# A change to a kernel

A Trainium2 kernel in Tile. Each change is traced through the code before it is run; then its result is given, and at the end why.

## The inputs

From the reference program:

~~~python
D_MODEL = 1024
BATCH = 1
SEQ = 256
DEPTH = 2
DEC_BATCH = 1
DEC_SEQ = 512
PAST_LEN = 128
EPS = 1e-6
NEG_INF = -1e30
Q_BLOCK = 128
CONV_CH = 256
CONV_WIDTH = 31
SGU_CH = 256
SGU_GROUPS = 4
SGU_CHUNK = 128
MLA_HEADS = 4
MLA_Q_RANK = 256
MLA_KV_RANK = 128
MLA_NOPE = 64
MLA_ROPE = 32
MLA_V = 64
MLA_THETA = 10000.0
DIL_GROUPS = ((128, 1), (512, 4), (2048, 16))
N_DIL = 3
DIL_HEADS = 4
DIL_HEAD_DIM = 64
ROPE_THETA = 500000.0
ROPE_DIMS = DIL_HEAD_DIM // 4
N_BRANCH = 4
D_FF = 2816
FFN_CONV_WIDTH = 3
N_A = 2 * CONV_CH
N_B = 2 * SGU_CH
N_C = MLA_Q_RANK + MLA_KV_RANK + MLA_ROPE
N_D = 3 * N_DIL * DIL_HEADS * DIL_HEAD_DIM
N_G = N_BRANCH * D_MODEL
N_IN = N_A + N_B + N_C + N_D + N_G
IN_SPLITS = (N_A, N_A + N_B, N_A + N_B + N_C, N_A + N_B + N_C + N_D)
kernel_name = 'hybrid_gated_encoder'
~~~

The reference program's inputs, by name, type and shape:

~~~text
x_prompt: float32 [1, 256, 1024]
x_sample: float32 [1, 512, 1024]
attn_norm: float32 [2, 1024]
w_in: float32 [2, 1024, 7840]
conv_w: float32 [2, 31, 256]
conv_b: float32 [2, 256]
conv_ln_g: float32 [2, 256]
conv_ln_b: float32 [2, 256]
conv_w_o: float32 [2, 256, 1024]
sgu_ln_g: float32 [2, 256]
sgu_ln_b: float32 [2, 256]
sgu_w_s: float32 [2, 4, 128, 128]
sgu_b_s: float32 [2, 4, 128]
sgu_w_o: float32 [2, 256, 1024]
mla_g_cq: float32 [2, 256]
mla_g_ckv: float32 [2, 128]
mla_w_uq: float32 [2, 256, 384]
mla_w_ukv: float32 [2, 128, 512]
mla_g_qn: float32 [2, 96]
mla_g_kn: float32 [2, 96]
mla_w_o: float32 [2, 256, 1024]
dil_g_qn: float32 [2, 64]
dil_g_kn: float32 [2, 64]
dil_w_o: float32 [2, 256, 1024]
w_out: float32 [2, 1024, 1024]
ffn_norm: float32 [2, 1024]
ffn_w_up: float32 [2, 1024, 5632]
ffn_conv_w: float32 [2, 3, 5632]
ffn_conv_b: float32 [2, 5632]
ffn_w_down: float32 [2, 2816, 1024]
~~~

## The kernel

This version passes the check below. Parts that the changes do not touch are left out, as marked.

~~~python
import math
from contextlib import ExitStack
import numpy as np
import concourse.bass as bass
import concourse.tile as tile
from concourse import mybir
F32 = mybir.dt.float32
F32R = mybir.dt.float32r
I32 = mybir.dt.int32
AF = mybir.ActivationFunctionType
ALU = mybir.AluOpType
AX = mybir.AxisListType
DEPTH = 2
EPS = 1e-6
BIG = 1e30
NS, NP = 512, 256
NT = NS + NP
# ... lines 18 to 24 stand in the diff
HC = {}
def _table(dst, items):
    o = 0
    for name, n in items:
        dst[name] = (o, n)
        o += n
    return o
N_MC = _table(MC, (("conv_w", 62), ("conv_b", 2), ("cln_g", 2), ("cln_b", 2), ("sgu_b", 4), ("gcq", 2), ("gckv", 1), ("mrow", 64), ("drow", 32), ("mcol", 2), ("dcol", 2)))
N_FC = _table(FC, (("an", 8), ("fn", 8), ("fw", 132), ("fb", 44)))
N_HC = _table(HC, (("ident", 128), ("qs", 1), ("m0", 256), ("m2s", 128), ("m1p", 128), ("m2p", 128),
                   ("dc0", 48), ("ds0", 48), ("dc1", 48), ("ds1", 48), ("mc", 96), ("ms", 96)))
N_HK = N_HC - 384
# ... lines 37 to 40 left out
def layer_units(i, l):
    w_in = i["w_in"][l]
    out = []
    def tok(w):
        for k in range(w.shape[0] // 128):
            out.append(w[128 * k:128 * k + 128])
# ... lines 47 to 88 left out
def host_consts():
# ... lines 90 to 104 left out
    dil = np.stack([4 * p, 4 * p + 1, 4 * p + 2, 4 * p + 3, 2 * p, 2 * p + 1], 1)
    for nm, pos in (("0", nat), ("1", dil)):
# ... lines 107 to 147 left out
class Net:
    WB = 11
    RB = 3
    NB = 24
    def __init__(self, ctx, tc, depth, widths, xin, wu, mcd, fcd, mud, hcd, out):
        self.tc, self.nc, self.depth, self.widths = tc, tc.nc, depth, widths
        self.xin, self.wu, self.mcd, self.fcd, self.mud, self.out = xin, wu, mcd, fcd, mud, out
        self.hcd = hcd
        def pool(name, **kw):
            return ctx.enter_context(tc.tile_pool(name=name, bufs=1, **kw))
        self.pc = pool("const")
        self.pw = pool("w")
        self.ph = pool("h")
# ... lines 161 to 163 left out
        self.now = 0.0
        self.fast, self.slow = [], []
        self.ui = self.pi = self.di = 0
        self.live = 0
# ... lines 168 to 170 left out
        self.nrm = {}
# ... lines 172 to 177 left out
    def f(self, name):
        o, n = FC[name]
        return self.fct[:, o:o + n]
    def nm(self, s):
        self.n += 1
        return f"{s}_{self.n}"
    def mm_ps(self):
        return self.pps.tile([128, 1024], F32, tag="mm", name=self.nm("mm"), bufs=2)
    def ps(self, shape=(128, 512)):
        return self.pps.tile(list(shape), F32, tag="ps", name=self.nm("ps"), bufs=4)
    def st(self, n):
        return self.pc.tile([128, n], F32, tag=f"st{(n + 7) // 8}", name=self.nm("st"), bufs=8)
    def b(self, shape=(128, NT), dt=F32):
        return self.ph.tile(list(shape), dt, tag="b", name=self.nm("b"), bufs=self.NB)
    def s(self, n=512):
        return self.pm.tile([128, n], F32, tag="s", name=self.nm("s"), bufs=self.ns)
    def q(self, us):
        self.now += us
        if self.lo_due:
            self.flush_lo()
        self.step(self.now)
    def step(self, t):
        for e in list(self.fast):
            while e[0] <= t:
                try:
                    e[0] = max(e[0], self.now - 2.0) + next(e[1])
                except StopIteration:
                    self.fast.remove(e)
                    break
        if self.slow and self.slow[0][0] <= t:
            e = self.slow[0]
            try:
                e[0] = max(e[0], self.now - 2.0) + next(e[1])
            except StopIteration:
                self.slow.pop(0)
                if self.slow:
                    self.slow[0][0] = self.now
    def go_fast(self, gen, delay=0.0):
        self.fast.append([self.now + delay, gen])
    def go(self, gen):
        e = [self.now, gen]
        self.slow.append(e)
        return e
    def drain(self, e=None):
        while (e in self.slow) if e is not None else (self.slow or self.fast):
# ... lines 223 to 232 stand in the diff
            self.live += 1
            n = self.widths[i % len(self.widths)]
            hi = self.pw.tile([128, n], F32R, tag="whi", name=self.nm("whi"), bufs=self.WB)
            nc.scalar.copy(hi, self.raws[i])
            self.lo_due.append((i, n, hi))
            if len(self.lo_due) > 1:
                self.flush_lo(1)
    def load_raw(self):
        total = self.depth * len(self.widths)
        while self.di < total and self.di < self.pi + self.RB - len(self.lo_due):
            nu = len(self.widths)
            n = self.widths[self.di % nu]
            raw = self.pw.tile([128, n], F32, tag="raw", name=self.nm("raw"), bufs=self.RB)
            self.nc.sync.dma_start(out=raw, in_=self.wu[self.di // nu, self.di % nu, :, 0:n])
            self.raws[self.di] = raw
            self.di += 1
    def flush_lo(self, keep=0):
        nc = self.nc
        while len(self.lo_due) > keep:
            i, n, hi = self.lo_due.pop(0)
            lo = self.pw.tile([128, n], F32R, tag="wlo", name=self.nm("wlo"), bufs=self.WB)
            nc.vector.tensor_sub(lo, self.raws.pop(i), hi.bitcast(F32))
            self.ready[i] = (hi, lo)
            self.load_raw()
    def unit(self):
        if self.ui not in self.ready:
            self.top_up()
            self.flush_lo()
        u = self.ready.pop(self.ui)
        self.ui += 1
        return u
    def release(self):
        self.live -= 1
        self.top_up()
    def split(self, hi, lo, src, scale=1.0):
        nc = self.nc
        if isinstance(scale, float) and scale == 1.0:
            nc.scalar.copy(hi, src)
            nc.vector.tensor_sub(lo, src, hi.bitcast(F32))
        else:
            nc.scalar.activation(hi, src, AF.Identity, scale=scale)
            nc.vector.scalar_tensor_tensor(lo, src, scale, hi.bitcast(F32), op0=ALU.mult, op1=ALU.subtract)
    def fm(self, segs, wts, xs, rel=0):
        nc = self.nc
        K = len(wts)
        us = 3 * sum(c1 - c0 for _, c0, c1 in segs) / 2400.0
        for k in range(K):
            wh, wl = wts[k]
            xh, xl = xs[k]
            for i, (w, x) in enumerate(((wh, xh), (wh, xl), (wl, xh))):
                for ap, c0, c1 in segs:
                    nc.tensor.matmul(ap, w, x[:, c0:c1], start=(k == 0 and i == 0), stop=(k == K - 1 and i == 2))
            if rel and k % rel == rel - 1:
                self.release()
            self.q(us)
    def fm_k(self, units):
# ... lines 289 to 362 stand in the diff
        nc = self.nc
        p = self.ps([128, 2, 128])
        for f in range(2):
            nc.tensor.transpose(p[:, f, :], src[:, 128 * f:128 * f + 128], self.ident)
        for f in range(2):
            self.split(b[f][0][:, 128 * t:128 * t + 128], b[f][1][:, 128 * t:128 * t + 128], p[:, f, :], scale)
    def rope_tables(self, dst, cos, sin, row, n, sc):
# ... lines 370 to 372 left out
        for i, tb in enumerate((cos, sin)):
# ... lines 374 to 377 left out
    def rope(self, r, tab, t, nt, n):
        nc = self.nc
        shp = [128, 2 * nt, 4, 2 * n]
        w = self.pm.tile(shp, F32, tag="rt", name=self.nm("rt"), bufs=1)
# ... lines 382 to 387 left out
    def pipe(self, jobs, w):
        n = len(jobs)
        for i in range(n + 2):
            for group in (((0, 0), (6, 2)), ((1, 0), (3, 1)), ((2, 0), (4, 1), (5, 2))):
                for f, back in group:
                    j = i - back - int(f == 6)
                    if 0 <= j < n:
                        jobs[j][f]()
                yield w / 3.0
        for j in (n - 1,):
# ... lines 398 to 423 stand in the diff
        ms = self.st(12)
        nc.vector.tensor_scalar(ms[:, 0:6], self.css[:, 0:6], 1.0 / 256, EPS, op0=ALU.mult, op1=ALU.add)
        nc.vector.tensor_scalar(ms[:, 6:12], self.css[:, 6:12], 1.0 / 128, EPS, op0=ALU.mult, op1=ALU.add)
        r = self.rsqrt(ms, 12)
        wuq, wuk = self.b(), self.b((128, 512))
        nc.sync.dma_start(out=wuq, in_=self.mud[self.l, :, 0:768])
        nc.sync.dma_start(out=wuk, in_=self.mud[self.l, :, 768:1280])
        tab = self.b((128, 2, 6, 2, 32))
        self.rope_tables(tab, self.h("mc"), self.h("ms"), self.m("mrow"), 16, -(96.0 ** -0.5))
# ... lines 433 to 435 left out
        cT = [self.b() for _ in range(3)]
        gains = (self.m("gcq")[:, 0:1], self.m("gcq")[:, 1:2], self.m("gckv")[:, 0:1])
        for t0, n in SEQS:
            for t in range(t0, t0 + n):
                c = self.cz[t]
# ... lines 441 to 443 left out
            for f in range(3):
                p = self.ps()
                for t in range(n):
                    nc.tensor.transpose(p[:, 128 * t:128 * t + 128], self.cz[t0 + t][:, 128 * f:128 * f + 128],
                                        self.ident)
                nc.scalar.activation(cT[f][:, 128 * t0:128 * (t0 + n)], p[:, 0:128 * n], AF.Identity, scale=gains[f])
                yield 0.7
        v = [self.b((128, 3, 256)) for _ in range(2)]
        qk = []
        held = []
        for t in range(8):
# ... lines 455 to 462 left out
            cols = slice(128 * t, 128 * t + 128)
# ... lines 464 to 472 left out
            ss = self.st(8)
# ... lines 474 to 483 left out
            ms = self.st(8)
# ... lines 485 to 505 left out
        jobs = [self.mla_job(t0, n, t, hh, qkT, v, b) for t0, n in SEQS for t in range(t0, t0 + n) for hh in range(4)]
        yield from self.pipe(jobs, 1.7)
    def mla_job(self, t0, n, t, hh, qkT, v, b):
# ... lines 509 to 527 left out
        def copy():
            e["PT"] = PT = self.s(S)
            pt = e.pop("pt")
            if hh % 2:
                nc.scalar.copy(PT, pt[:, 0:S])
            else:
                nc.vector.tensor_copy(PT, pt[:, 0:S])
            e["r"] = r = self.st(1)
            nc.vector.reciprocal(r, e["l"])
        def value():
            e["po"] = po = self.ps((128, 64))
            PT = e.pop("PT")
            for kb in range(n):
                nc.tensor.matmul(po, PT[:, 128 * kb:128 * kb + 128],
                                 v[(t0 + kb) // 3][:, (t0 + kb) % 3, 64 * hh:64 * hh + 64], start=(kb == 0),
                                 stop=(kb == n - 1))
        def done():
            if hh == 0:
                self.mo = self.pm.tile([128, 256], F32, tag="mo", name=self.nm("mo"), bufs=2)
            nc.vector.tensor_scalar_mul(self.mo[:, 64 * hh:64 * hh + 64], e.pop("po"), e["r"])
            if hh == 3:
                self.go_fast(self.late_bin(b, self.mo, t), 1.0)
        return score, low, expo, turn, copy, value, done
    def late_bin(self, b, o, t, scale=1.0):
        self.to_bin(b, o, t, scale)
        yield 0.0
    def dcols(self, g, t):
        if g == 0:
            return slice(128 * t, 128 * t + 128)
        if t < 4:
            return slice(t, NS, 4)
        return slice(NS + t - 4, NT, 2)
    def dil_proj(self, g):
        nc = self.nc
        us = [self.unit() for _ in range(8)]
        qT = [self.b() for _ in range(2)]
        kT = [self.b() for _ in range(2)]
        for t in range(0, 6, 2):
# ... lines 566 to 590 stand in the diff
        dr = self.st(32)
        nc.vector.tensor_copy(dr, self.m("drow"))
        self.rope_tables(self.dtab[:, 0], self.h("dc0"), self.h("ds0"), self.m("drow"), 8, -0.125)
        self.rope_tables(self.dtab[:, 1], self.h("dc1"), self.h("ds1"), dr, 8, -0.125)
        dcol = self.m("dcol")
        nc.vector.tensor_mul(dcol[:, 0:1], dcol[:, 0:1], self.h("qs")[:, 0:1])
        yield 0.0
    def dil_sum(self, sq, dst):
        self.nc.vector.tensor_reduce(dst, sq.rearrange("p (h d) -> p h d", h=8), axis=AX.X, op=ALU.add)
        yield 0.0
    def dil_norm(self, g, t, ds, ss, qT, kT):
        nc = self.nc
        ms = self.st(16)
        nc.vector.tensor_scalar(ms, ss, 1.0 / 64, EPS, op0=ALU.mult, op1=ALU.add)
        r = self.rsqrt(ms, 16)
        yield 3.0
        ds = [d.rearrange("p (a h d) -> p a h d", a=2, h=4) for d in ds]
        for x in range(2):
            d = ds[x].rearrange("p a h d -> p (a h) d")
            nc.vector.tensor_mul(d, d, r[:, 8 * x:8 * x + 8].unsqueeze(2).broadcast_to([128, 8, 64]))
            self.rope(ds[x][:, :, :, 0:16], self.dtab[:, int(g > 0)], t + x, 1, 8)
            ds[x] = d
        yield 2.5
        dcol = self.m("dcol")
        for x in range(2):
            q = self.ps([128, 4, 128])
            for i in range(4):
                nc.tensor.transpose(q[:, i, :], ds[x][:, 2 * i:2 * i + 2, :], self.ident)
            cols = slice(128 * (t + x), 128 * (t + x) + 128)
            for i in range(2):
                nc.scalar.activation(qT[i][:, cols], q[:, i, :], AF.Identity, scale=dcol[:, 0:1])
                nc.vector.tensor_scalar_mul(kT[i][:, cols], q[:, 2 + i, :], dcol[:, 1:2])
            yield 0.7
    def dil_attn(self, g, qT, kT, v):
# ... lines 625 to 644 left out
        jobs = []
# ... lines 646 to 652 left out
    def dil_job(self, g, si, t0, n, i0, nt, par, qT, kT, v, vs, sh):
        nc = self.nc
        if g == 0:
            lo, hi = max(0, 128 * i0 - 64), min(128 * n, 128 * i0 + 192)
# ... lines 657 to 660 left out
            ts = ((t0 + i0, 128 * t0 + lo),)
        else:
            mk = self.h("m0")[:, 64:192] if (g, si) == (1, 0) else self.h(f"m{g}" + "sp"[si])
            W = 128
            ts = tuple((t, 128 * t) for t in (t0 + i0, t0 + i0 + 1))
# ... lines 666 to 683 left out
        def expo():
            P = e["P"]
            for x in range(nt):
                for y in range(2):
                    nc.scalar.activation(P[:, 2 * x + y, :], P[:, 2 * x + y, :], AF.Exp,
                                         bias=sh["om"][:, x, y, par:par + 1], scale=-1.0,
                                         accum_out=sh["ol"][:, x, y, par:par + 1])
# ... lines 691 to 700 left out
        def copy():
            pt = e.pop("pt")
            e["PT"] = PT = self.s().rearrange("p (a q) -> p a q", a=4)
            if W == 192:
                for z, (a, c, _) in enumerate(blocks):
                    nc.vector.tensor_copy(PT[0:c - a, 2 * z:2 * z + 2, :], pt[0:c - a, 2 * z:2 * z + 2, :])
            else:
                nc.vector.tensor_copy(PT, pt)
        def value():
            PT = e.pop("PT")
            e["po"] = po = self.ps([128, nt, 2, 64])
            for x, (t, _) in enumerate(ts):
                for y in range(2):
                    hc = slice(64 * (2 * y + par), 64 * (2 * y + par) + 64)
# ... lines 715 to 733 left out
    def dil_merge(self):
# ... lines 735 to 745 left out
        for t in range(6):
# ... lines 747 to 750 left out
            mn = self.st(4)
            nc.vector.tensor_tensor(mn, nmx[:, 0, :], nmx[:, 1, :], op=ALU.min)
            nc.vector.tensor_tensor(mn, mn, nmx[:, 2, :], op=ALU.min)
            e = self.st(12)
            e3 = e.rearrange("p (g h) -> p g h", g=3)
            nc.vector.tensor_tensor(e3, mn.unsqueeze(1).broadcast_to([128, 3, 4]), nmx, op=ALU.subtract)
            nc.scalar.activation(e, e, AF.Exp)
            yield 1.0
            el = self.st(12).rearrange("p (g h) -> p g h", g=3)
            nc.vector.tensor_mul(el, e3, sx[:, :, 0:4])
            L = self.st(4)
            nc.vector.tensor_reduce(L, el.rearrange("p g h -> p h g"), axis=AX.X, op=ALU.add)
            rl = self.st(4)
            nc.vector.reciprocal(rl, L)
            w = self.st(12).rearrange("p (g h) -> p g h", g=3)
# ... lines 766 to 775 left out
    def conv_proj(self):
        nc = self.nc
        hc = [self.b() for _ in range(2)]
        for f in range(2):
            pa = self.mm_ps()
# ... lines 781 to 792 stand in the diff
        acc = [self.b() for _ in range(2)]
        w = self.m("conv_w")
        b2 = self.st(6)
        nc.vector.tensor_scalar_mul(b2[:, 0:2], self.m("conv_b"), 2.0)
        nc.vector.tensor_scalar_mul(b2[:, 2:4], self.m("cln_g"), 0.5)
        nc.vector.tensor_scalar_mul(b2[:, 4:6], self.m("cln_b"), 0.5)
        for f in range(2):
            nc.vector.tensor_scalar(acc[f], hc[f], w[:, 31 * f + 15:31 * f + 16], b2[:, f:f + 1],
                                    op0=ALU.mult, op1=ALU.add)
            yield 1.0
            for k in range(31):
# ... lines 804 to 806 left out
                for c0, c1 in ((0, NS), (NS, NT)):
                    o0, o1 = max(c0, c0 - d), min(c1, c1 - d)
                    nc.vector.scalar_tensor_tensor(acc[f][:, o0:o1], hc[f][:, o0 + d:o1 + d],
                                                   w[:, 31 * f + k:31 * f + k + 1], acc[f][:, o0:o1],
                                                   op0=ALU.mult, op1=ALU.add)
                yield 1.3
        mv = self.st(12)
        ct = []
        for t in range(6):
            p = self.ps([128, 2, 128])
# ... lines 817 to 821 left out
            nc.scalar.copy(c.rearrange("p (f q) -> p f q", f=2), p)
# ... lines 823 to 826 left out
            ct.append(c)
        ms = self.st(6)
        nc.vector.tensor_scalar_add(ms, mv.rearrange("p (t a) -> p t a", a=2)[:, :, 1], 4 * EPS)
        r = self.rsqrt(ms, 6)
        yield 1.5
        self.bins[0] = b = self.bin_tiles()
        for t in range(6):
            nc.vector.tensor_scalar(ct[t], ct[t], mv[:, 2 * t:2 * t + 1], r[:, t:t + 1], op0=ALU.subtract,
                                    op1=ALU.mult)
        yield 1.0
        for t0, n in SEQS:
            S = 128 * n
            cols = slice(128 * t0, 128 * (t0 + n))
            for f in range(2):
                p = self.ps()
# ... lines 842 to 844 left out
                nc.scalar.activation(y, p[:, 0:S], AF.Identity, scale=self.m("cln_g")[:, f:f + 1],
                                     bias=self.m("cln_b")[:, f:f + 1])
                th = self.s(S)
                nc.scalar.activation(th, p[:, 0:S], AF.Tanh, scale=b2[:, 2 + f:3 + f], bias=b2[:, 4 + f:5 + f])
                yield 1.5
                nc.vector.scalar_tensor_tensor(y, th, 1.0, y, op0=ALU.add, op1=ALU.mult)
                self.split(b[f][0][:, cols], b[f][1][:, cols], y, 0.5)
                yield 1.0
    def sgu(self):
        us = [self.unit() for _ in range(8)]
        self.bins[1] = b = self.bin_tiles()
# ... lines 856 to 872 stand in the diff
        yield 0.8
        nc.scalar.activation(q, q, AF.Tanh, scale=math.sqrt(2.0 / math.pi))
        yield 0.8
        nc.vector.scalar_tensor_tensor(u, q, 1.0, u, op0=ALU.add, op1=ALU.mult)
        bs = self.st(6)
        nc.vector.bn_stats(bs, u[:, 256:512])
        mv = self.st(2)
        nc.vector.bn_aggr(mv, bs)
        ms = self.st(1)
        nc.vector.tensor_scalar_add(ms, mv[:, 1:2], 4 * EPS)
        r = self.rsqrt(ms, 1)
        yield 1.5
        vv = u[:, 256:512]
        nc.vector.tensor_scalar(vv, vv, mv[:, 0:1], r, op0=ALU.subtract, op1=ALU.mult)
        nc.gpsimd.tensor_mul(vv, vv, self.sln[:, 0:256])
        nc.gpsimd.tensor_add(vv, vv, self.sln[:, 256:512])
        yield 3.0
        ws = self.ws
        po = self.ps([128, 4, 64])
        for g in range(4):
            nc.tensor.matmul(po[:, g, :], ws[:, 128 * g:128 * g + 128], vv[:, 64 * g:64 * g + 64], start=True,
                             stop=True)
        yield 0.5
        y = self.s(256)
        nc.vector.tensor_add(y.rearrange("p (g d) -> p g d", g=4), po,
                             self.m("sgu_b").unsqueeze(2).broadcast_to([128, 4, 64]))
        nc.gpsimd.tensor_mul(y, y, u[:, 0:256])
        yield 2.0
        self.to_bin(b, y, t, 0.5)
        yield 0.0
    def gating(self, bi, first, last):
        nc = self.nc
        b = self.bins[bi]
        for m in range(8):
            p = self.mm_ps()
            us = [self.unit(), self.unit()]
            if m % 2 == 0:
# ... lines 910 to 916 stand in the diff
                    [(wo[0][:, o + 128 * k:o + 128 * k + 128], wo[1][:, o + 128 * k:o + 128 * k + 128])
                     for k in range(2)], b, rel=2 * (m % 2))
            nc.vector.scalar_tensor_tensor(t, t, 1.0, y[:, 0:NT], op0=ALU.add, op1=ALU.mult)
            if first:
                self.acc.append(t)
# ... lines 922 to 924 left out
            if last:
                hi, lo = self.b(dt=F32R), self.b(dt=F32R)
                self.mg.append((hi, lo))
                self.go_fast(self.late_split(hi, lo, a), 2.0)
                self.acc[m] = None
        self.bins[bi] = None
    def late_split(self, hi, lo, a):
        nc = self.nc
        nc.scalar.activation(hi, a, AF.Identity, scale=0.5)
# ... lines 934 to 944 stand in the diff
        self.xs = []
        self.norm_begin()
        src = self.xin if self.l == 0 else self.xsp
        for m in range(8):
            x = self.b()
            nc.sync.dma_start(out=x, in_=src[m])
            self.xs.append(x)
# ... lines 952 to 961 stand in the diff
                    p = self.ps()
                else:
                    if i % 4 == 0:
# ... lines 965 to 974 stand in the diff
        n = c1 - c0
        nc.vector.scalar_tensor_tensor(u[:, c0 + 1:c1], z[:, 0:n - 1], w[:, 3 * col:3 * col + 1], u[:, c0 + 1:c1],
                                       op0=ALU.mult, op1=ALU.add)
        nc.vector.scalar_tensor_tensor(u[:, c0:c1 - 1], z[:, 1:n], w[:, 3 * col + 2:3 * col + 3], u[:, c0:c1 - 1],
                                       op0=ALU.mult, op1=ALU.add)
    def ffn_mid(self, u, z, col):
        self.nc.scalar.activation(u, z, AF.Identity, scale=self.f("fw")[:, 3 * col + 1:3 * col + 2],
                                  bias=self.f("fb")[:, col:col + 1])
    def ffn_half(self, col):
# ... lines 984 to 989 stand in the diff
        return u
    def ffn_first(self, cols):
# ... lines 992 to 1001 stand in the diff
    def ffn_glu(self, a, b, hi, lo):
        nc = self.nc
        t = self.s(NT)
        nc.scalar.activation(t, a, AF.Tanh, scale=0.5)
        yield 1.2
        nc.vector.scalar_tensor_tensor(t, t, 1.0, a, op0=ALU.add, op1=ALU.mult)
        nc.gpsimd.tensor_mul(t, t, b)
        yield 3.0
        nc.scalar.activation(hi, t, AF.Identity, scale=0.5)
        yield 1.2
        nc.vector.scalar_tensor_tensor(lo, t, 0.5, hi.bitcast(F32), op0=ALU.mult, op1=ALU.subtract)
        yield 0.0
    def ffn(self):
# ... lines 1015 to 1017 left out
        for si, step in enumerate(FF_ORDER):
            j0, n = FF_GROUPS[int(step[1])]
            if step[0] == "u":
                for j in range(j0, j0 + n):
# ... lines 1022 to 1024 left out
                        a, b = self.ffn_half(j), self.ffn_half(NFF + j)
                    gs[j] = self.b(dt=F32R), self.b(dt=F32R)
                    self.go_fast(self.ffn_glu(a, b, *gs[j]), 0.5)
                continue
            last = si == len(FF_ORDER) - 1
            xs = [gs.pop(j) for j in range(j0, j0 + n)]
# ... lines 1031 to 1045 stand in the diff
                    self.fm(self.full(p), us, xs_, rel)
                    nc.vector.tensor_add(x, x, p[:, 0:NT])
# ... lines 1048 to 1054 stand in the diff
        return fct
    def run(self):
        nc, tc = self.nc, self.tc
        self.xsp = self.pd.tile([8, 128, NT], F32, tag="xsp", name="xsp", bufs=1)
        self.hc = self.pc.tile([128, N_HK], F32, tag="hc", name="hc")
        self.ident = self.h("ident")
        self.ones = self.pc.tile([128, 128], F32, tag="ones", name="ones")
        self.mhalf = self.pc.tile([128, 16], F32, tag="mhalf", name="mhalf")
        nc.vector.memset(self.ones, 1.0)
# ... lines 1064 to 1111 stand in the diff
        nc, pm = self.nc, self.pm
        self.mct = pm.tile([128, N_MC], F32, tag="mc", name=self.nm("mc"))
        nc.sync.dma_start(out=self.mct, in_=self.mcd[self.l])
        self.do = self.pd.tile([3, NT, 264], F32, tag="do", name=self.nm("do"), bufs=2)
        self.rc = self.b((128, 384))
        nc.sync.dma_start(out=self.rc, in_=self.hcd[:, N_HK:N_HC])
        self.dtab = pm.tile([128, 2, 2, 6, 2, 16], F32, tag="dtab", name=self.nm("dtab"))
# ... lines 1119 to 1122 left out
        self.go_fast(self.dil_tables(), 14.0)
        hc = self.conv_proj()
# ... lines 1125 to 1130 left out
        ea = self.go(self.conv_post(hc))
        del hc, t
# ... lines 1133 to 1141 left out
def build(tc, depth, widths, xin, wu, mcd, fcd, mud, hcd, out):
# ... lines 1143 to 1146 left out
def pack(inputs, depth=DEPTH):
    i = {k: np.asarray(v) for k, v in inputs.items()}
    x = np.concatenate([i["x_sample"][0], i["x_prompt"][0]], axis=0)
    xin = np.ascontiguousarray(x.T).reshape(8, 128, NT)
    us = [layer_units(i, l) for l in range(depth)]
# ... lines 1152 to 1176 left out
~~~

## The check

Each version is built for the chip and then run in the instruction-level simulator with its race detector on. The run must end, and the outputs must be finite and agree with the reference within bounds. A version can fail by a data race, a semaphore race, a deadlock, NaN or inf, wrong values, a read of memory that it has not written, or a refusal by the build. The simulator fills memory that was never written with NaN and refuses most reads of bytes that still belong to an earlier tile. Tile gives a tile its slot at its first write; tiles of one tag take their slots in the order in which the code first writes them, while other ready work may be reordered; a deadlock over slots is found when the kernel is built.

## Change 1, to the kernel above

~~~diff
--- before.py
+++ after.py
@@ -18,7 +18,7 @@
 SEQS = ((0, 4), (4, 2))
 GATE_ORDER = (2, 1, 3, 0)
 NFF = 22
-FF_GROUPS = ((0, 4), (4, 4), (8, 4), (12, 4), (16, 4), (20, 2))
+FF_GROUPS = ((0, 2), (2, 4), (6, 4), (10, 4), (14, 4), (18, 4))
 FF_ORDER = ("u0", "u1", "d0", "u2", "d1", "u3", "d2", "u4", "d3", "u5", "d4", "d5")
 MC = {}
 FC = {}
@@ -223,10 +223,10 @@
             t = min([x[0] for x in self.fast] + [x[0] for x in self.slow[:1]])
             self.now = max(self.now, t)
             self.step(self.now)
-    def top_up(self):
+    def top_up(self, most=WB):
         nc = self.nc
         total = self.depth * len(self.widths)
-        while self.pi < total and self.live < self.WB:
+        while self.pi < total and self.live < most:
             self.load_raw()
             i = self.pi
             self.pi += 1
@@ -289,74 +289,98 @@
         return [(u[0][:, 128 * k:128 * k + 128], u[1][:, 128 * k:128 * k + 128]) for u in units for k in range(4)]
     def full(self, p):
         return ((p[:, 0:NS], 0, NS), (p[:, NS:NT], NS, NT))
-    def tm(self, ap, cols, wts, rel=0):
+    def tm(self, outs, wts, rel=0):
         nc = self.nc
         n = wts[0][0].shape[-1]
         for k in range(8):
             hh, hl = self.hs[k]
             wh, wl = wts[k]
-            for i, (x, w) in enumerate(((hh, wh), (hh, wl), (hl, wh))):
-                nc.tensor.matmul(ap, x[:, cols], w, start=(k == 0 and i == 0), stop=(k == 7 and i == 2))
+            for ap, cols in outs:
+                for i, (x, w) in enumerate(((hh, wh), (hh, wl), (hl, wh))):
+                    nc.tensor.matmul(ap, x[:, cols], w, start=(k == 0 and i == 0), stop=(k == 7 and i == 2))
             if rel and k % rel == rel - 1:
                 self.release()
-            self.q(3 * n / 2400.0)
+            self.q(3 * n * len(outs) / 2400.0)
     def rsqrt(self, ms, n):
         r = self.st(n)
         self.nc.gpsimd.tensor_tensor(r, ms, self.mhalf[:, 0:n], op=ALU.pow)
         return r
     def norm_begin(self):
         t = self.pc.tile([128, NT], F32, tag="ssq", name=self.nm("ssq"))
-        self.ssq = {0: t[:, 0:NS], NS: t[:, NS:NT]}
-    def norm_add(self, k, x, c0, c1):
-        nc = self.nc
+        self.ssq = t
+        self.rbc = t
+        self.rt = {0: self.pc.tile([128, 8], F32, tag="rt0", name=self.nm("rt0"), bufs=2),
+                   NS: self.pc.tile([128, 4], F32, tag="rt1", name=self.nm("rt1"), bufs=2)}
+        self.xg = {0: [], NS: []}
+        self.hs = [(self.ph.tile([128, NT], F32R, tag="hh", name=self.nm("hh"), bufs=8),
+                    self.ph.tile([128, NT], F32R, tag="hl", name=self.nm("hl"), bufs=8)) for _ in range(8)]
+    def x_gen(self, k, x, g, c0, c1):
+        nc = self.nc
+        hi, lo = (t[:, c0:c1] for t in self.hs[k])
+        nc.scalar.activation(hi, x[:, c0:c1], AF.Identity, scale=g[:, k:k + 1])
         if k == 0:
-            nc.scalar.activation(self.ssq[c0], x[:, c0:c1], AF.Square)
+            nc.scalar.activation(self.ssq[:, c0:c1], x[:, c0:c1], AF.Square)
         else:
             t = self.s(c1 - c0)
             nc.scalar.activation(t, x[:, c0:c1], AF.Square)
-            nc.vector.tensor_add(self.ssq[c0], self.ssq[c0], t)
-    def norm_tiles(self):
-        self.hs = [(self.ph.tile([128, NT], F32R, tag="hh", name=self.nm("hh"), bufs=8),
-                    self.ph.tile([128, NT], F32R, tag="hl", name=self.nm("hl"), bufs=8)) for _ in range(8)]
-    def norm_gen(self, xs, g, c0, c1):
-        nc = self.nc
-        n = (c1 - c0) // 128
+        yield 0.9
+        nc.vector.scalar_tensor_tensor(lo, x[:, c0:c1], g[:, k:k + 1], hi.bitcast(F32), op0=ALU.mult,
+                                       op1=ALU.subtract)
+        if k:
+            nc.gpsimd.tensor_add(self.ssq[:, c0:c1], self.ssq[:, c0:c1], t)
+    def x_in(self, k, x, g, c0, c1):
+        e = [self.now, self.x_gen(k, x, g, c0, c1)]
+        self.xg[c0].append(e)
+        e[0] += next(e[1])
+        self.fast.append(e)
+    def run_out(self, e, n=None):
+        if any(x is e for x in self.fast):
+            for _ in e[1]:
+                if n is not None and e[2] >= n:
+                    return
+            self.fast = [x for x in self.fast if x is not e]
+    def x_done(self, c0):
+        for e in self.xg[c0]:
+            self.run_out(e)
+        self.xg[c0] = []
+    def norm_gen(self, c0, dil, e):
+        nc = self.nc
+        n = 4 if c0 == 0 else 2
+        self.x_done(c0)
+        cols = [slice(c0 + 128 * t, c0 + 128 * t + 128) for t in range(n)]
+        if dil:
+            cols += [slice(c0 + t, c0 + 128 * n, n) for t in range(n)]
         stp = self.ps()
-        for t in range(n):
-            nc.tensor.matmul(stp[:, t:t + 1], self.ssq[c0][:, 128 * t:128 * t + 128], self.ones[:, 0:1],
-                             start=True, stop=True)
-        ms = self.st(n)
-        nc.vector.tensor_scalar(ms, stp[:, 0:n], 1.0 / 1024, EPS, op0=ALU.mult, op1=ALU.add)
-        r = self.rsqrt(ms, n)
-        yield 1.5
-        dg = self.s(c1 - c0)
+        for i, c in enumerate(cols):
+            nc.tensor.matmul(stp[:, i:i + 1], self.ssq[:, c], self.ones[:, 0:1], start=True, stop=True)
+        w = len(cols)
+        ms = self.st(w)
+        nc.vector.tensor_scalar(ms, stp[:, 0:w], 1.0 / 1024, EPS, op0=ALU.mult, op1=ALU.add)
+        r = self.rt[c0]
+        nc.gpsimd.tensor_tensor(r[:, 0:w], ms, self.mhalf[:, 0:w], op=ALU.pow)
+        e[2] = 1
+        yield 5.5
+        dg = self.s(128 * n)
         for t in range(n):
             nc.vector.tensor_scalar_mul(dg[:, 128 * t:128 * t + 128], self.ident, r[:, t:t + 1])
+        yield 1.0
+        bc = self.ps()
+        nc.tensor.matmul(bc[:, 0:128 * n], self.ones, dg, start=True, stop=True)
         yield 0.5
-        bc = self.ps()
-        nc.tensor.matmul(bc[:, 0:c1 - c0], self.ones, dg, start=True, stop=True)
-        yield 0.3
-        prev = None
-        for k in range(8):
-            t = self.s(c1 - c0)
-            nc.vector.scalar_tensor_tensor(t, xs[k][:, c0:c1], g[:, k:k + 1], bc[:, 0:c1 - c0],
-                                           op0=ALU.mult, op1=ALU.mult)
-            hi, lo = self.hs[k][0][:, c0:c1], self.hs[k][1][:, c0:c1]
-            nc.scalar.copy(hi, t)
-            if prev:
-                prev[0].tensor_sub(prev[1], prev[2], prev[3].bitcast(F32))
-            prev = (nc.gpsimd if k in (1, 3, 5) else nc.vector, lo, t, hi)
-            yield 0.5
-        prev[0].tensor_sub(prev[1], prev[2], prev[3].bitcast(F32))
-    def norm(self, xs, g, c0, delay=0.0):
-        self.nrm[c0] = [self.now + delay, self.norm_gen(xs, g, c0, NS if c0 == 0 else NT)]
-        self.fast.append(self.nrm[c0])
-    def finish(self, c0):
-        e = self.nrm.pop(c0, None)
-        if e and any(x is e for x in self.fast):
-            for _ in e[1]:
-                pass
-            self.fast = [x for x in self.fast if x is not e]
+        nc.scalar.copy(self.rbc[:, c0:c0 + 128 * n], bc[:, 0:128 * n])
+    def norm(self, c0, dil, delay):
+        e = [self.now + delay, None, 0]
+        e[1] = self.norm_gen(c0, dil, e)
+        self.nrm[c0] = e
+        self.fast.append(e)
+    def finish(self, c0, n=None):
+        e = self.nrm.get(c0)
+        if e and not (n is not None and e[2] >= n):
+            self.run_out(e, n)
+    def r_of(self, g, t):
+        r, n, i = (self.rt[0], 4, t) if t < 4 else (self.rt[NS], 2, t - 4)
+        i += n * int(g > 0)
+        return r[:, i:i + 1]
     def bin_tiles(self):
         return [(self.b(dt=F32R), self.b(dt=F32R)) for _ in range(2)]
     def to_bin(self, b, src, t, scale=1.0):
@@ -398,26 +422,27 @@
             jobs[j][6]()
     def mla_proj(self):
         nc = self.nc
-        self.finish(0)
         us = [self.unit() for _ in range(8)]
         self.cz = []
         self.css = self.st(12)
         self.kr = self.st(6)
-        for t in range(6):
-            if t == 4:
-                self.finish(NS)
-                self.xs = None
-            if t % 2 == 0:
-                pp = self.mm_ps()
-            p = pp[:, 512 * (t % 2):512 * (t % 2) + 512]
-            self.tm(p[:, 0:416], slice(128 * t, 128 * t + 128), us, rel=int(t == 5))
-            c = self.b((128, 416))
-            nc.scalar.copy(c, p[:, 0:416])
-            j = self.s(256)
-            nc.scalar.activation(j, c[:, 0:256], AF.Square, accum_out=self.css[:, t:t + 1])
-            nc.scalar.activation(j[:, 0:128], c[:, 256:384], AF.Square, accum_out=self.css[:, 6 + t:7 + t])
-            nc.scalar.activation(j[:, 128:160], c[:, 384:416], AF.Square, accum_out=self.kr[:, t:t + 1])
-            self.cz.append(c)
+        for ts in ((0, 1, 2, 3), (4, 5)) if self.l == 0 else ((0, 1), (2, 3), (4, 5)):
+            c0 = NS * int(ts[0] == 4)
+            self.x_done(c0)
+            if self.l == 0 and c0:
+                ps = [self.ps() for _ in ts]
+            else:
+                ps = [p[:, o:o + 512] for p in [self.mm_ps() for _ in ts[::2]] for o in (0, 512)]
+            self.tm([(p[:, 0:416], slice(128 * t, 128 * t + 128)) for t, p in zip(ts, ps)], us, rel=int(ts[-1] == 5))
+            self.finish(c0, 1)
+            for t, p in zip(ts, ps):
+                c = self.b((128, 416))
+                nc.scalar.activation(c, p[:, 0:416], AF.Identity, scale=self.r_of(0, t))
+                j = self.s(256)
+                nc.scalar.activation(j, c[:, 0:256], AF.Square, accum_out=self.css[:, t:t + 1])
+                nc.scalar.activation(j[:, 0:128], c[:, 256:384], AF.Square, accum_out=self.css[:, 6 + t:7 + t])
+                nc.scalar.activation(j[:, 128:160], c[:, 384:416], AF.Square, accum_out=self.kr[:, t:t + 1])
+                self.cz.append(c)
     def mla(self):
         nc = self.nc
         yield 1.0
@@ -566,25 +591,26 @@
             p = self.mm_ps()
             ss = self.st(16)
             ds = []
+            zs = [p[:, 0:512], p[:, 512:1024]]
+            self.tm([(zs[x], self.dcols(g, t + x)) for x in range(2)], us, rel=int(t == 4))
             for x in range(2):
-                z = p[:, 512 * x:512 * x + 512]
-                self.tm(z, self.dcols(g, t + x), us, rel=int(t + x == 5))
+                r = self.r_of(g, t + x)
                 sq = self.s()
-                nc.scalar.activation(sq, z, AF.Square)
+                nc.scalar.activation(sq, zs[x], AF.Square, scale=r)
                 d = self.b((128, 512))
-                nc.scalar.copy(d, z)
+                nc.scalar.activation(d, zs[x], AF.Identity, scale=r)
                 ds.append(d)
-                self.go_fast(self.dil_sum(sq, ss[:, 8 * x:8 * x + 8]), 0.8)
-            self.go_fast(self.dil_norm(g, t, ds, ss, qT, kT), 1.0)
+                self.go_fast(self.dil_sum(sq, ss[:, 8 * x:8 * x + 8]), 0.8 + 0.6 * x)
+            self.go_fast(self.dil_norm(g, t, ds, ss, qT, kT), 2.0)
         us = [self.unit() for _ in range(4)]
         wts = [(u[0][:, 256 * k:256 * k + 256], u[1][:, 256 * k:256 * k + 256]) for u in us for k in range(2)]
         v = [self.b((128, 3, 256)) for _ in range(2)]
-        for t in range(6):
-            if t % 3 == 0:
-                pp = self.mm_ps()
-            p = pp[:, 256 * (t % 3):256 * (t % 3) + 256]
-            self.tm(p, self.dcols(g, t), wts, rel=2 * int(t == 5))
-            nc.scalar.copy(v[t // 3][:, t % 3, :], p)
+        for t in range(0, 6, 2):
+            p = self.mm_ps()
+            self.tm([(p[:, 512 * x:512 * x + 256], self.dcols(g, t + x)) for x in range(2)], wts, rel=2 * int(t == 4))
+            for x in range(2):
+                nc.scalar.activation(v[(t + x) // 3][:, (t + x) % 3, :], p[:, 512 * x:512 * x + 256], AF.Identity,
+                                     scale=self.r_of(g, t + x))
         return qT, kT, v
     def dil_tables(self):
         nc = self.nc
@@ -781,12 +807,16 @@
             self.fm(self.full(pa), self.fm_k([self.unit(), self.unit()]), self.hs, rel=4)
             pg = self.mm_ps()
             self.fm(self.full(pg), self.fm_k([self.unit(), self.unit()]), self.hs, rel=4)
+            self.finish(0)
+            self.finish(NS)
             t = self.b()
-            nc.scalar.activation(t, pg[:, 0:NT], AF.Tanh, scale=0.5)
+            nc.vector.tensor_mul(t, pg[:, 0:NT], self.rbc)
+            nc.scalar.activation(t, t, AF.Tanh, scale=0.5)
             self.go_fast(self.conv_glu(hc[f], t, pa), 1.2)
         return hc
     def conv_glu(self, hc, t, pa):
         self.nc.vector.scalar_tensor_tensor(hc, t, 1.0, pa[:, 0:NT], op0=ALU.add, op1=ALU.mult)
+        self.nc.gpsimd.tensor_mul(hc, hc, self.rbc)
         yield 0.0
     def conv_post(self, hc):
         nc = self.nc
@@ -856,17 +886,18 @@
         self.sln, self.ws = self.b((128, 512)), self.b((128, 512))
         self.nc.sync.dma_start(out=self.sln, in_=self.mud[self.l, :, 1280:1792])
         self.nc.sync.dma_start(out=self.ws, in_=self.mud[self.l, :, 1792:2304])
-        for t in range(6):
-            if t % 2 == 0:
-                pp = self.mm_ps()
-            p = pp[:, 512 * (t % 2):512 * (t % 2) + 512]
-            self.tm(p, slice(128 * t, 128 * t + 128), us, rel=int(t == 5))
-            self.go_fast(self.sgu_tile(t, p, b))
+        for t in range(0, 6, 2):
+            p = self.mm_ps()
+            self.tm([(p[:, 512 * x:512 * x + 512], slice(128 * (t + x), 128 * (t + x) + 128)) for x in range(2)], us,
+                    rel=int(t == 4))
+            for x in range(2):
+                self.go_fast(self.sgu_tile(t + x, p[:, 512 * x:512 * x + 512], b), 2.0 * x)
     def sgu_tile(self, t, p, b):
         nc = self.nc
         q, u = self.s(), self.b((128, 512))
-        nc.scalar.activation(q, p, AF.Square)
-        nc.scalar.copy(u, p)
+        r = self.r_of(0, t)
+        nc.scalar.activation(q, p, AF.Square, scale=r)
+        nc.scalar.activation(u, p, AF.Identity, scale=r)
         yield 0.8
         nc.vector.tensor_scalar(q, q, 0.044715, 1.0, op0=ALU.mult, op1=ALU.add)
         nc.vector.tensor_mul(q, q, u)
@@ -910,7 +941,8 @@
                 wo = self.unit()
             self.fm(self.full(p), self.fm_k(us), self.hs, rel=4)
             t = self.b()
-            nc.scalar.activation(t, p[:, 0:NT], AF.Tanh, scale=0.5)
+            nc.vector.tensor_mul(t, p[:, 0:NT], self.rbc)
+            nc.scalar.activation(t, t, AF.Tanh, scale=0.5)
             y = self.mm_ps()
             o = 256 * (m % 2)
             self.fm(self.full(y),
@@ -934,11 +966,11 @@
         yield 1.2
         nc.vector.scalar_tensor_tensor(lo, a, 0.5, hi.bitcast(F32), op0=ALU.mult, op1=ALU.subtract)
         yield 0.0
-    def x_update(self, ps, xt, m, c0, c1):
-        self.nc.vector.tensor_add(xt[:, c0:c1], xt[:, c0:c1], ps)
+    def x_update(self, ps, x, m, g, c0, c1):
+        self.nc.vector.tensor_add(x[:, c0:c1], x[:, c0:c1], ps)
         for a, b in ((0, NS), (NS, NT)):
             if c0 <= a and b <= c1:
-                self.norm_add(m, xt, a, b)
+                self.x_in(m, x, g, a, b)
     LAG = 5
     def proj_out(self):
         nc = self.nc
@@ -952,10 +984,10 @@
         for m in range(8 - self.LAG):
             p = self.mm_ps()
             self.fm(self.full(p), self.fm_k([self.unit(), self.unit()]), self.mg, rel=4)
-            self.x_update(p[:, 0:NT], self.xs[m], m, 0, NT)
+            self.x_update(p[:, 0:NT], self.xs[m], m, self.f("fn"), 0, NT)
         jobs = [(m, self.fm_k([self.unit(), self.unit()]), self.mg, self.xs[m], 4) for m in range(8 - self.LAG, 8)]
-        self.lagged(jobs)
-    def lagged(self, jobs, fin=None):
+        self.lagged(jobs, self.f("fn"), False)
+    def lagged(self, jobs, g, dil, fin=None):
         for c0, c1 in ((0, NS), (NS, NT)):
             for i, (m, us, xs, x, rel) in enumerate(jobs):
                 if c0 == 0:
@@ -965,10 +997,10 @@
                         pp = self.mm_ps()
                     p = pp[:, 256 * (i % 4):256 * (i % 4) + 256]
                 self.fm(((p[:, 0:c1 - c0], c0, c1),), us, xs, rel if c0 else 0)
-                self.x_update(p[:, 0:c1 - c0], x, m, c0, c1)
+                self.x_update(p[:, 0:c1 - c0], x, m, g, c0, c1)
                 if fin:
                     fin(m, x, c0, c1)
-            self.finish_cols(c0)
+            self.norm(c0, dil, 4.5)
     def ffn_conv(self, u, z, col, c0, c1):
         nc = self.nc
         w = self.f("fw")
@@ -984,6 +1016,7 @@
         u = self.s(NT)
         p = self.mm_ps()
         self.fm(self.full(p), self.fm_k([self.unit(), self.unit()]), self.hs, 4)
+        self.nc.vector.tensor_mul(p[:, 0:NT], p[:, 0:NT], self.rbc)
         self.ffn_mid(u, p[:, 0:NT], col)
         for c0, c1 in ((0, NS), (NS, NT)):
             self.ffn_conv(u, p[:, c0:c1], col, c0, c1)
@@ -992,10 +1025,12 @@
         wts = [self.fm_k([self.unit(), self.unit()]) for _ in cols]
         us = [self.s(NT) for _ in cols]
         for c0, c1 in ((0, NS), (NS, NT)):
-            self.finish(c0)
+            self.x_done(c0)
             for col, w, u in zip(cols, wts, us):
                 z = self.ps()
                 self.fm(((z[:, 0:c1 - c0], c0, c1),), w, self.hs, 4 * int(c0 > 0))
+                self.finish(c0)
+                self.nc.vector.tensor_mul(z[:, 0:c1 - c0], z[:, 0:c1 - c0], self.rbc[:, c0:c1])
                 self.ffn_mid(u[:, c0:c1], z[:, 0:c1 - c0], col)
                 self.ffn_conv(u, z, col, c0, c1)
         return us
@@ -1031,15 +1066,16 @@
             if not last:
                 for m in range(8):
                     p = self.mm_ps()
-                    self.fm(self.full(p), self.fm_k([self.unit()]), xs, 4)
+                    o = n * (m % (4 // n))
+                    if o == 0:
+                        us = self.fm_k([self.unit()])
+                    self.fm(self.full(p), us[o:o + n], xs, n * int(o + n == 4))
                     nc.vector.tensor_add(self.xs[m], self.xs[m], p[:, 0:NT])
                 continue
             self.drain()
             jobs = []
             for m in range(8):
-                if m % 2 == 0:
-                    us = self.fm_k([self.unit()])
-                jobs.append((m, us[2 * (m % 2):2 * (m % 2) + 2], xs, self.xs[m], 2 * (m % 2)))
+                jobs.append((m, self.fm_k([self.unit()]), xs, self.xs[m], 4))
             if last_l:
                 for m, us, xs_, x, rel in jobs:
                     p = self.mm_ps()
@@ -1048,7 +1084,7 @@
                     nc.sync.dma_start(out=self.out[m], in_=x)
             else:
                 self.norm_begin()
-                self.lagged(jobs, lambda m, x, c0, c1: nc.sync.dma_start(out=self.xsp[m, :, c0:c1], in_=x[:, c0:c1]))
+                self.lagged(jobs, self.nan, True, lambda m, x, c0, c1: nc.sync.dma_start(out=self.xsp[m, :, c0:c1], in_=x[:, c0:c1]))
     def load_fc(self, l):
         fct = self.pc.tile([128, N_FC], F32, tag="fc", name=self.nm("fc"), bufs=2)
         self.nc.sync.dma_start(out=fct, in_=self.fcd[l])
@@ -1064,48 +1100,36 @@
         nc.vector.memset(self.mhalf, -0.5)
         with tc.tile_pool(name="first", bufs=1) as pm:
             self.pm, self.ns = pm, 4
+            self.fct = self.load_fc(0)
             self.norm_begin()
-            self.xs = []
-            self.xs = [self.b() for _ in range(8)]
+            xs = [self.b() for _ in range(8)]
             for c0, c1 in ((0, NS), (NS, NT)):
                 for k in range(8):
-                    nc.sync.dma_start(out=self.xs[k][:, c0:c1], in_=self.xin[k, :, c0:c1])
-                if c0 == 0:
-                    self.fct = self.load_fc(0)
-                    nc.sync.dma_start(out=self.hc[:, 0:128], in_=self.hcd[:, 0:128])
-                    self.load_raw()
-            nc.sync.dma_start(out=self.hc[:, 128:N_HK], in_=self.hcd[:, 128:N_HK])
-            self.norm_tiles()
+                    nc.scalar.dma_start(out=xs[k][:, c0:c1], in_=self.xin[k, :, c0:c1])
             for c0, c1 in ((0, NS), (NS, NT)):
                 for k in range(8):
-                    self.norm_add(k, self.xs[k], c0, c1)
-                self.norm(self.xs, self.f("an"), c0, 5.0 * int(c0 > 0))
-                if c0 == 0:
-                    self.finish(c0)
-                    self.top_up()
-                    self.flush_lo()
+                    if c0 == 0:
+                        self.top_up(k + 1)
+                        self.flush_lo()
+                    self.x_in(k, xs[k], self.f("an"), c0, c1)
+                    if c0 == 0 and k == 3:
+                        nc.sync.dma_start(out=self.hc[:, 0:128], in_=self.hcd[:, 0:128])
+                    self.x_done(c0)
+                self.norm(c0, True, 30.0)
+            nc.sync.dma_start(out=self.hc[:, 128:N_HK], in_=self.hcd[:, 128:N_HK])
         for l in range(self.depth):
             self.l = l
             nfct = self.load_fc(l + 1) if l + 1 < self.depth else None
             with tc.tile_pool(name=f"mix{l}", bufs=1) as pm:
                 self.pm, self.ns = pm, 7
                 self.mixer()
-                def fin(c0):
-                    if c0 == 0:
-                        self.norm_tiles()
-                    self.norm(self.xs, self.f("fn"), c0, 5.0 * int(c0 > 0))
-                self.finish_cols = fin
                 self.proj_out()
                 self.mg = None
-                self.finish(0)
             with tc.tile_pool(name=f"ffn{l}", bufs=1) as pm:
                 self.pm, self.ns = pm, 7
-                def fin2(c0):
-                    if c0 == 0:
-                        self.norm_tiles()
+                if nfct is not None:
                     o, n = FC["an"]
-                    self.norm(self.xs, nfct[:, o:o + n], c0, 5.0 * int(c0 > 0))
-                self.finish_cols = fin2
+                    self.nan = nfct[:, o:o + n]
                 self.ffn()
             self.fct = nfct
     def mixer(self):
~~~

### Trace

1. Hunks in order.
 - `FF_GROUPS`: the 2-wide group moves from last to first.
 - `top_up(most)`: cap on `live`.
 - `tm`: takes several (psum, cols) outputs per k.
 - `norm_*`: `rbc` shares the `ssq` tile; new `rt0`, `rt1`; `hs` now holds x·g, split; `x_gen`, `x_in`, `run_out`, `x_done`, staged `norm_gen`, `r_of`.
 - `mla_proj`, `dil_proj`, `sgu`: row scale r at evacuation.
 - `conv_proj`, `conv_glu`, `gating`, `ffn_half`, `ffn_first`: multiply by `rbc`.
 - `x_update`, `lagged`: call `x_in`, then `norm(c0, dil, 4.5)`.
 - `ffn`: unit packing by n.
 - `run`: x loads on the ACT queue, paced start, `finish(0)` and the `fin` hooks removed.

2. FFN units. For d0, n=2: m=0 gives o=0, takes a unit, rel=0; m=1 gives o=2, rel=2, K=2, so k=1 releases once. That is 4 units and 4 releases. For d1 to d4, o=0, K=4, rel=4: 8 units, 8 releases. For d5, eight `fm_k([self.unit()])` calls hold 8 units, below `WB = 11`; `rel if c0 else 0` releases each once in the NS pass. The host packing in `layer_units` is left out and stays undecided there.

3. `tm` and PSUM. For l=0, ts=(0,1,2,3) uses `for p in [self.mm_ps() for _ in ts[::2]] for o in (0, 512)`: two mm tiles, four separate 2 KiB banks. ts=(4,5) uses two ps tiles. Each output opens its group in its own bank, so one `start` does not clear another's bits; the Trainium skill's PSUM page makes that region the bank times the quadrants. In `dil_proj` v, outputs sit at 0:256 and 512:768, again two banks. `finish(NS, 1)` adds `stp`, the third ps tile of 4.
 The rel counts: `int(ts[-1]==5)` releases 8 for 8 units, and `2*int(t == 4)` releases 4 for 4. These balance.

4. Statistics. `x_in` immediately emits hi and, for k=0, Square into `ssq[:, c0:c1]`; later k emit a GpSimd add in the second stage. Can an add precede k=0's write? In `lagged` and in `proj_out`, m=0 comes first and its Square is in the immediate stage, so no. `norm_gen` opens with `self.x_done(c0)`, so all adds precede the `stp` matmuls. In `stp`, eight one-column groups share a bank, each complete after one matmul; later starts clear bits, not data.
 The dilated columns `slice(c0 + t, c0 + 128 * n, n)` hold 128 entries and equal `dcols`: t=0 gives slice(0,512,4), t=4 gives slice(512,768,2). `r_of(1,5)` reads `rt[NS]` column 1+2=3, written because w=4. `mhalf` is 16 wide and w is at most 8.

5. `rbc` over `ssq`. The copy to `rbc` follows the `stp` reads through tracked dependencies. Is `self.rbc` renamed while an old reader is untraced? `norm_begin` in `proj_out` follows gating; in ffn it follows `self.drain()`. The old tile's readers are traced already. `conv_proj` calls both `finish` before its first `rbc` read; `ffn_first` calls `finish(c0)` before each multiply. The GpSimd operands `hc`, `rbc`, `t`, `ssq` are SBUF. `tensor_mul(p, p, rbc)` is VectorE with one PSUM input and fp32 output, legal.

6. Generator bookkeeping. `step` iterates `list(self.fast)`; could `run_out` delete an entry that `step` then removes, raising an error? x entries of a c0 are appended before that c0's norm, so when the norm deletes them the copied list has already passed them. `finish(c0, 1)` stops after the first yield, with `e[2] = 1`, r written. The entry stays in `fast` and resumes later. This closes.

7. First load. `xs` go by ACT DMA before `x_in` reads; `fct` is loaded before `self.f("an")`; `ident` is loaded at k=3, before `dg`. `top_up(k + 1)` goes up to 8, then the default resumes. `x_done` after every `x_in` leaves no `first` tile pending. The norms at delay 30 allocate from `self.pm` when run, hence from mix0.

8. Pool ends. The removed `self.finish(0)` stood before mix closed. Now the last `x_in` (m=7, NS) has written `t = self.s(...)` from the mix pool, and its add is still pending, since no q follows. Its read is traced under the ffn pool.
 For the NS loop in ffn, each k costs 3·256/2400=0.32, 8 jobs × 4 k = 10.24. Norm 0 starts at 4.8, its next time is 4.5+5.5=10.0, so `dg` is written at 10.24 in the ffn pool and read by the `bc` matmul under mix1. In `proj_out`, 5×8×0.32=12.8, so norm 0 has ended there.

9. Does a late read lose its bytes? The tile's release depends on all its accessors and slots are assigned after tracing, so the late add and the `bc` matmul hold `t` and `dg`. `mct`, `dtab` and the rest of mix1 would then wait for those readers. Can that wait close a ring? The add needs only `t` and `ssq`; the `bc` matmul needs `dg` and `ones`. Neither needs a mix1 tile. Matmuls traced ahead of `bc` need `hs` and weights from pool w, already fetched ahead to the depth of 11. No ring appears. A builder check on access after a pool's end is not shown, so this is the open risk.

10. Values. (x·g·W)·r equals the old product up to rounding. The Square with `scale=r` gives (r z)². tanh gets 0.5·z·rbc; `conv_glu` gives (t+1)·pa·rbc, the same factor 2 as before. `ffn_mid` sees scaled z before its bias, and the conv taps read the scaled PSUM.

11. Space. `rt0` and `rt1` add under a KiB; `ssq` and `hs` keep their sizes. Keeping Python names such as `xs` longer matters only if references hold slots; releases rest on accessors.

12. Balance: counts, banks, columns and scaling agree. The riskiest access is the late read of `dg` and `t` across a pool's end, closed by the release following all accessors. A build refusal or a foreign-bytes read there is the main alternative. The forecast is a pass with moderate confidence.

Verdict before the run: it passes the check (chance of passing: 60 in 100).

### Result

The version passed the check.

## Why change 1 passed

A near version deadlocked:

~~~text
DeadlockException: Deadlock detected!
Tile whi_63_193 (needed by I-194, InstTensorCopy from kernel.py::236) is waiting for a slot of tag 'whi' of pool 'w' (bufs=11); all of that tag's slots are held by whi_32_131, whi_33_133, whi_36_139, whi_39_145, whi_42_151, whi_45_157, whi_48_163, whi_51_169, whi_54_175, whi_57_181, whi_60_187.
Tile raw_68_203 (needed by I-204, InstDMACopy from kernel.py::246) is waiting for a slot of tag 'raw' of pool 'w' (bufs=3); all of that tag's slots are held by raw_59_185, raw_62_191, raw_65_197.
If the tiles on a line above must be live at the same time, raise bufs= for their tag or give some of them another tag.
[cut]
~~~

From that version to this one:

~~~diff
--- before.py
+++ after.py
@@ -224,8 +224,8 @@
             self.now = max(self.now, t)
             self.step(self.now)
-    def top_up(self, n=WB):
+    def top_up(self, most=WB):
         nc = self.nc
         total = self.depth * len(self.widths)
-        while self.pi < total and self.live < n:
+        while self.pi < total and self.live < most:
             self.load_raw()
             i = self.pi
~~~

The place that the near version broke is the weight prefetch. `top_up` takes its cap as an argument, and its loop body also assigns `n = self.widths[i % len(self.widths)]`. Because the parameter is called `most`, `while self.pi < total and self.live < most` keeps comparing with 1 to 8 during the first loads and with `WB` afterwards. At most 11 units are then live, matching `bufs=self.WB` of tag `whi`.

In the near version the parameter was `n`. The first pass of the loop overwrote it with the unit's column width, as read from code; `self.live` then no longer met the intended limit, and the prefetch kept writing `whi` tiles before the matmuls that free earlier ones were traced. The message fits: `whi_32_131` to `whi_60_187` are eleven held tiles, and `whi_63_193` is the twelfth, asked for by the `InstTensorCopy` that is likely `nc.scalar.copy(hi, self.raws[i])`. The three `raw` slots likely stall behind it, since a raw is freed only after its copy and its `tensor_sub`. The message is cut, so the full ring is not printed.

The deciding rule is ordinary Python rebinding in the code; the slot limit is stated by the message. The rename is the only difference between the two versions.

The trace in hindsight. The forecast was right. Step 12 decided it from balanced counts plus the late pool read of steps 8 and 9. Recounted, 4 and 8 units per group, 10.24 and 12.8 of modelled time, column 3 of `rt[NS]`, and 11 `whi` slots all hold. The gap is that steps 1 and 7 took the cap in `top_up(most)` as working and never compared the parameter with the names assigned in the loop, which is where the near version broke. Step 2 rests on the left-out packing in `layer_units`, and step 9 on a guess about the builder's treatment of access after a pool ends. The pass settles both for this build and check; the chip was not run.

To carry over. When a prefetch loop gets its cap as a parameter, check that no assignment in the loop body rebinds that name, then compare the largest live count with `bufs` of the tag it fills.
